# A change to a kernel

A Trainium2 kernel in Tile. Each change is traced through the code before it is run; then its result is given, and at the end why.

## The inputs

From the reference program:

~~~python
D_MODEL = 1024
BATCH = 1
SEQ = 1024
DEPTH = 1
HYENA_WIDTH = D_MODEL // 2
ATTN_WIDTH = D_MODEL - HYENA_WIDTH
ATTN_HEAD_DIM = 64
ATTN_HEADS = ATTN_WIDTH // (2 * ATTN_HEAD_DIM)
IN_WIDTH = 3 * HYENA_WIDTH + 3 * ATTN_WIDTH
FILTER_EMB_DIM = 33
FILTER_ORDER = 64
FILTER_TARGET = 1e-2
FILTER_FAST_DECAY_PCT = 0.3
FILTER_SLOW_DECAY_PCT = 1.5
D_FF = 4 * D_MODEL
ROPE_THETA = 10000.0
Q_BLOCK = 128
NORM_EPS = 1e-6
SUBLN_EPS = 1e-5
kernel_name = 'hybrid_hyena_diffattn_encoder_block'
F32 = jnp.float32
_first_inputs = setup_inputs
_narrow_inputs = setup_inputs
~~~

The reference program's inputs, by name, type and shape:

~~~text
x: float32 [1, 1024, 1024]
attn_pre_gain: float32 [1, 1024]
attn_post_gain: float32 [1, 1024]
w_in: float32 [1, 1024, 3072]
conv_w: float32 [1, 3, 1536]
conv_b: float32 [1, 1536]
filt_w1: float32 [1, 33, 64]
filt_b1: float32 [1, 64]
filt_w2: float32 [1, 64, 64]
filt_b2: float32 [1, 64]
filt_w3: float32 [1, 64, 64]
filt_b3: float32 [1, 64]
filt_w4: float32 [1, 64, 1024]
filt_freq: float32 [1, 64]
filt_bias: float32 [1, 512]
lam_q1: float32 [1, 64]
lam_k1: float32 [1, 64]
lam_q2: float32 [1, 64]
lam_k2: float32 [1, 64]
subln_gain: float32 [1, 128]
w_out: float32 [1, 1024, 1024]
mlp_pre_gain: float32 [1, 1024]
mlp_post_gain: float32 [1, 1024]
w_up: float32 [1, 1024, 4096]
w_down: float32 [1, 4096, 1024]
~~~

## The kernel

This version passes the check below. Parts that the changes do not touch are left out, as marked.

~~~python
import math
from contextlib import ExitStack
import concourse.bass as bass
import concourse.tile as tile
from concourse import mybir
from concourse.masks import make_identity
from concourse._compat import with_exitstack
F32 = mybir.dt.float32
F32R = mybir.dt.float32r
I32 = mybir.dt.int32
AF = mybir.ActivationFunctionType
ALU = mybir.AluOpType
AX = mybir.AxisListType
PSUM = bass.MemoryType.PSUM
P = 128
D = 1024
L = 1024
KT = D // P
HW = 512
NH = 4
DH = 64
NF = 32
EPS = 1e-6
SUB_EPS = 1e-5
DEPTH = 1
MIX0 = (0,)
MIX = (1, 2)
HP = 100
ORDER = (4, 8, "mlp", 5, 9, "s0", 6, 10, "s1", 7, 11)
LAG = 2
STK = 2
SPLIT = 0
VSTEP = {i: (2 * i, 2 * i + 1) for i in range(4)}
PSTEP = (6, 8, 10, 12, 14, 16, 18, 20)
LAG2 = 4
LAM_INIT = 0.8 - 0.6 * math.exp(0.0)
MAGIC = 12582912.0
PI_LO = 3.1415925
# ... lines 39 to 42 left out
def encoder_block(ctx, tc, a, out):
    nc = tc.nc
    mm = nc.tensor.matmul
    act = nc.scalar.activation
    V = nc.vector
    G = nc.gpsimd
    cp = ctx.enter_context(tc.tile_pool(name="cp", bufs=1))
    sm = ctx.enter_context(tc.tile_pool(name="sm", bufs=4))
    S = ctx.enter_context(tc.tile_pool(name="S", bufs=1))
    psum = {}
    def psum_phase(n, **bufs):
        if "ctx" in psum:
            psum["ctx"].__exit__(None, None, None)
        psum["ctx"] = tc.tile_pool(name=f"ps{n}", bufs=1, space=PSUM, reuse_waits="tile")
        psum["pool"] = psum["ctx"].__enter__()
        psum["bufs"] = bufs
    psum_phase(0, b2=2, b1=4)
    NBUF = {"A": 32, "B": 12, "W": 6, "T": 8, "U": 6}
    def slot(tag, shape, dt, name):
        return S.tile(shape, dt, tag=tag, bufs=NBUF[tag], name=name)
    def bank(name, tag="b1"):
        return psum["pool"].tile([P, 512], F32, tag=tag, bufs=psum["bufs"][tag], name=name)
    def bank2(name):
        return psum["pool"].tile([P, 1024], F32, tag="b2", bufs=psum["bufs"]["b2"], name=name)
    def f32(t):
        return t.bitcast(F32)
    def rsqrt(v, n, name):
        r = sm.tile([P, n], F32, tag="rs_r", name=name + "_r")
        h = sm.tile([P, n], F32, tag="rs_h", name=name + "_h")
        t = sm.tile([P, n], F32, tag="rs_t", name=name + "_t")
        V.tensor_scalar(out=r.bitcast(I32), in0=v.bitcast(I32), scalar1=-0.5, scalar2=1597463007.0,
                        op0=ALU.mult, op1=ALU.add)
        V.tensor_scalar(out=h, in0=v, scalar1=-0.5, scalar2=None, op0=ALU.mult)
        for _ in range(3):
            V.tensor_tensor(out=t, in0=r, in1=r, op=ALU.mult)
            V.tensor_tensor(out=t, in0=t, in1=h, op=ALU.mult)
            V.scalar_tensor_tensor(out=r, in0=t, scalar=1.5, in1=r, op0=ALU.add, op1=ALU.mult)
        return r
    def mean_rstd(ssq, n, name):
        v = sm.tile([P, n], F32, tag="rs_v", name=name + "_v")
        r = sm.tile([P, n], F32, tag="rs_r", name=name + "_r")
        t = sm.tile([P, n], F32, tag="rs_t", name=name + "_t")
        act(out=t, in_=ssq, func=AF.Sqrt, scale=1.0 / D, bias=eps_t)
        V.tensor_scalar(out=v, in0=ssq, scalar1=-0.5 / D, scalar2=-0.5 * EPS, op0=ALU.mult, op1=ALU.add)
        V.reciprocal(out=r, in_=t)
        if n == 1:
            V.scalar_tensor_tensor(out=t, in0=r, scalar=v, in1=r, op0=ALU.mult, op1=ALU.mult)
        else:
            V.tensor_tensor(out=t, in0=r, in1=r, op=ALU.mult)
            V.tensor_tensor(out=t, in0=t, in1=v, op=ALU.mult)
        V.scalar_tensor_tensor(out=r, in0=t, scalar=1.5, in1=r, op0=ALU.add, op1=ALU.mult)
        return r
    eps_t = cp.tile([P, 1], F32, name="eps_t")
    V.memset(eps_t, EPS)
    warm = cp.tile([P, 1], F32, name="warm")
    act(out=warm, in_=eps_t, func=AF.Sqrt)
    ident = cp.tile([P, P], F32, name="ident")
    make_identity(nc, ident)
    ones = cp.tile([P, 1], F32, name="ones")
    V.memset(ones, 1.0)
# ... lines 103 to 105 left out
    def load_x(i):
        xt = slot("T", [P, D], F32, f"x{i}")
        nc.sync.dma_start(out=xt, in_=xv[i // 2, i % 2])
        xs.append(xt)
    for i in range(4):
        load_x(i)
# ... lines 112 to 115 left out
    def load_rows():
        nc.sync.dma_start(out=rows[8:44], in_=a["conv_w"].rearrange("o w (k p) -> (o w k) p", p=P))
        nc.sync.dma_start(out=rows[44:56], in_=a["conv_b"].rearrange("o (k p) -> (o k) p", p=P))
        nc.sync.dma_start(out=rows[56:57], in_=a["subln_gain"])
        for n, nm in enumerate(("filt_b1", "filt_b2", "filt_b3", "filt_freq")):
            nc.sync.dma_start(out=rows[57 + n:58 + n].rearrange("o (g f) -> o g f", g=2),
                              in_=a[nm].rearrange("(o g) f -> o g f", g=1).broadcast_to([1, 2, 64]))
    cols = cp.tile([P, 64], F32, name="cols")
    sub8 = cp.tile([P, 1], F32, name="sub8")
    gcols = cp.tile([P, 8], F32, name="gcols")
    def load_cols(t, to):
        n = t.shape[0]
        colp = bank("colp")
        nc.tensor.transpose(out=colp[:, 0:n], in_=t, identity=ident[0:n, 0:n])
        V.tensor_copy(out=to, in_=colp[:, 0:n])
    def pre_gain(k):
        return gcols[:, k:k + 1]
    def conv_w(w, c):
        return cols[:, 8 + w * 12 + c:9 + w * 12 + c]
    def conv_b(c):
        return cols[:, 44 + c:45 + c]
    def col_raw(w, c, name, tag="W"):
        raw = slot(tag, [P, KT, P], F32, name + "_raw")
        nc.sync.dma_start(out=raw, in_=w.rearrange("(k p) n -> p k n", p=P)[:, :, c * P:(c + 1) * P])
        return raw
    def col_split(raw, name, tag="W"):
        return col_split_as(raw, name, tag, [P, KT, P])
    def col_split_as(raw, name, tag, shape):
        hi = slot(tag, shape, F32R, name + "_hi")
        act(out=hi, in_=raw, func=AF.Copy)
        lo = slot(tag, shape, F32R, name + "_lo")
        G.tensor_tensor(out=lo, in0=raw, in1=f32(hi), op=ALU.subtract)
        return hi, lo
    def col_weights(w, c, name, tag="W"):
        return col_split(col_raw(w, c, name, tag), name, tag)
    wcols = {}
    pj = {}
    def project_k(c, hf, k):
        if c not in pj:
            if c not in wcols:
                wcols[c] = col_weights(a["w_in"][0], c, f"wi{c}")
            pj[c] = bank2(f"pj{c}")
        hi, lo = wcols[c]
        for n, (w, s) in enumerate(((hi, 0), (hi, 1), (lo, 0))):
            mm(out=pj[c][:, hf * 512:hf * 512 + 512], lhsT=w[:, k, :], rhs=hT[k][s][hf],
               start=(k == 0 and n == 0), stop=(k == KT - 1 and n == 2))
    def project(c):
        if c not in pj:
            for hf in range(2):
                for k in range(KT):
                    project_k(c, hf, k)
        return pj[c]
    hT = [[[None, None] for _ in range(2)] for _ in range(KT)]
    ssq = cp.tile([P, 8], F32, name="ssq")
    xn = {}
    def square(i):
        xn[i] = slot("U" if i < 4 else "B", [P, D], F32, f"xn{i}")
        act(out=xn[i], in_=xs[i], func=AF.Square, accum_out=ssq[:, i:i + 1])
    def normalize(i0, n):
        r = mean_rstd(ssq[:, i0:i0 + n], n, f"n1_{i0}")
        for i in range(n):
            V.tensor_scalar(out=xn[i0 + i], in0=xs[i0 + i], scalar1=r[:, i:i + 1], scalar2=None, op0=ALU.mult)
    def norm_t(hf, k):
        tp = bank(f"n1t{hf}_{k}")
        for i in range(4):
            nc.tensor.transpose(out=tp[:, i * P:(i + 1) * P], in_=xn[4 * hf + i][:, k * P:(k + 1) * P], identity=ident)
        hi = slot("A", [P, 512], F32R, f"hT{k}_{hf}_0")
        lo = slot("A", [P, 512], F32R, f"hT{k}_{hf}_1")
        act(out=hi, in_=tp, func=AF.Identity, scale=pre_gain(k))
        V.scalar_tensor_tensor(out=lo, in0=tp, scalar=pre_gain(k), in1=f32(hi), op0=ALU.mult, op1=ALU.subtract)
        hT[k][0][hf], hT[k][1][hf] = hi, lo
    E = mybir.EngineType
    with tc.manual_schedule(engines={E.PE, E.Activation, E.DVE, E.Pool}):
# ... lines 189 to 199 left out
        wcols[4] = col_split(raws[4], "wi4")
# ... lines 201 to 227 left out
        wcols[9] = col_split(raws[9], "wi9", "B")
        for k in range(KT):
            project_k(8, 1, k)
    def short_conv(c, tag, name):
        pt = project(c)
        o = slot(tag, [P, L], F32, name)
        act(out=o, in_=pt, func=AF.Identity, scale=conv_w(1, c), bias=conv_b(c))
        for (w, od, id_, n) in ((0, 256, 0, 768), (0, 1, 768, 255), (2, 0, 256, 768), (2, 768, 1, 255)):
            V.scalar_tensor_tensor(out=o[:, od:od + n], in0=pt[:, id_:id_ + n], scalar=conv_w(w, c),
                                   in1=o[:, od:od + n], op0=ALU.mult, op1=ALU.add)
        return o
    g_dram = [[tc.dram_tile([P, 2, 512], F32, name=f"gd{u}_{m}") for m in range(2)] for u in range(4)]
    q_dram = [[tc.dram_tile([P, 2, 512], F32, name=f"pq{u}_{m}") for m in range(2)] for u in range(4)]
    fwd_cache = {}
    def load_fwd(kt, name):
        ts = []
        for j in range(4):
            t = slot("B", [P, 2, 2, 2, P], F32R, f"fw{name}{kt}_{j}")
            G.dma_start(out=t.rearrange("p a b c k -> p (a b c k)"), in_=a["c_fwd"][kt, j])
            ts.append(t)
        return ts
    def dft(pt, col, fw, cs, rhs):
        n = 0
        for rt in range(2):
            for (s, o) in ((0, 0), (0, 1), (1, 0)):
                mm(out=pt[:, col:col + 256], lhsT=fw[:, rt, cs, s, :], rhs=rhs(o, rt),
                   start=(n == 0), stop=(n == 5))
                n += 1
    def copy_bank(pt, name):
        t = slot("T", [P, 512], F32, name)
        nc.scalar.copy(out=t, in_=pt)
        return t
    def slots_of(b0, b2, b1, b3, o1, o3, name):
# ... lines 261 to 263 left out
        V.tensor_tensor(out=e[:, 0, :], in0=b0, in1=b2s, op=ALU.add)
        V.tensor_tensor(out=e[:, 1, :], in0=b0, in1=b2s, op=ALU.subtract)
        b3s = copy_bank(b3, f"b3{name}")
        V.tensor_tensor(out=o[:, 0, :], in0=b1, in1=b3s, op=ALU.add)
# ... lines 268 to 274 left out
        X = [slot("T", [P, 2, 512], F32, f"X{m}{name}") for m in range(2)]
# ... lines 276 to 279 left out
    def filter_mlp():
# ... lines 281 to 292 left out
        for n in range(3):
# ... lines 294 to 304 left out
            h = cp.tile([P, 512], F32, tag="gb2", name=f"h{n}") if n == 2 else slot("B", [P, 512], F32, f"h{n}")
            act(out=h, in_=ag, func=AF.Sin)
        h3 = h
        w4sd = cp.tile([P, 2, HW], F32, tag="gb1", name="w4sd")
        V.tensor_tensor(out=w4sd[:, 0, :], in0=w4[:, 0, :], in1=w4[:, 1, :], op=ALU.add)
        V.tensor_tensor(out=w4sd[:, 1, :], in0=w4[:, 0, :], in1=w4[:, 1, :], op=ALU.subtract)
        return h3, w4sd
    def filter_spectrum(hf):
# ... lines 313 to 334 left out
        for kt in range(2):
            fw = load_fwd(kt, f"g{hf}")
            def pair(j, cs, name):
                pt = bank(name)
                dft(pt, 0, fw[j], cs, lambda o, rt: hsd[j][o][:, rt, 0, :])
                dft(pt, 256, fw[j], 1 - cs, lambda o, rt: hsd[j][o][:, rt, 1, :])
                return pt
# ... lines 342 to 348 left out
            X = slots_of(b0, b2, b1, b3, o1, o3, nm)
            for m in range(2):
                nc.sync.dma_start(out=g_dram[2 * kt + hf][m], in_=X[m])
    def conv_unit(kt, hf, fw, uv):
        u = 2 * kt + hf
        c0 = hf * 256
        nm = f"u{hf}{kt}"
# ... lines 356 to 361 left out
        X = slots_of(bs[0], bs[2], bs[1], bs[3], None, None, nm)
        Y = []
# ... lines 364 to 379 left out
        V.tensor_tensor(out=ab[:, 0, :], in0=y0, in1=y1, op=ALU.add)
        V.tensor_tensor(out=ab[:, 1, :], in0=y2, in1=y3, op=ALU.add)
        V.tensor_tensor(out=df[:, 0, :], in0=y0, in1=y1, op=ALU.subtract)
        V.tensor_tensor(out=df[:, 1, 0:256], in0=y3[:, 256:512], in1=y2[:, 256:512], op=ALU.subtract)
        V.tensor_tensor(out=df[:, 1, 256:512], in0=y2[:, 0:256], in1=y3[:, 0:256], op=ALU.subtract)
# ... lines 385 to 417 left out
    def rotary(t, hd):
        pt = project(12 + 4 * t + hd)
        nm = f"r{t}{hd}"
# ... lines 421 to 426 left out
        V.tensor_tensor(out=x_, in0=x_, in1=rope[0], op=ALU.mult)
        V.tensor_tensor(out=y_, in0=y_, in1=rope[1], op=ALU.mult)
        V.tensor_tensor(out=x_, in0=x_, in1=y_, op=ALU.add)
        hi, lo = y_.bitcast(F32R), x_.bitcast(F32R)
        act(out=hi, in_=x_, func=AF.Copy)
        G.tensor_tensor(out=lo, in0=x_, in1=y_, op=ALU.subtract)
        nc.sync.dma_start(out=qk_dram[t][hd][0:4:3], in_=f32(hi))
        nc.sync.dma_start(out=qk_dram[t][hd][1:3], in_=f32(lo))
    fw = None
    for hd in range(NH):
        if hd % 2 == 0:
            fw = load_fwd(hd // 2, "u")
# ... lines 439 to 442 left out
    for c in range(4):
        o = short_conv(c, "U", f"x0_{c}")
        nc.sync.dma_start(out=x0_dram[c], in_=o)
    vv = {}
    def v_weights(pr):
        ws = []
        for kh in range(2):
            nm = f"wv{pr}{kh}"
            raw = slot("B", [P, 4, 256], F32, nm + "_raw")
            nc.sync.dma_start(out=raw, in_=a["w_in"][0].rearrange("(k p) n -> p k n", p=P)[:, 4 * kh:4 * kh + 4, 2560 + pr * 256:2816 + pr * 256])
            ws.append(col_split_as(raw, nm, "B", [P, 4, 256]))
        return ws
    def v_tile(pr, ws, i, pt, col):
        hf, q0 = i // 4, (i % 4) * P
        n = 0
        for k in range(KT):
            for (s, o) in ((0, 0), (1, 0), (0, 1)):
                mm(out=pt[:, col:col + 256], lhsT=hT[k][s][hf][:, q0:q0 + P], rhs=ws[k // 4][o][:, k % 4, :],
                   start=(n == 0), stop=(n == 3 * KT - 1))
                n += 1
    def v_split(pr, i, n, pt):
        if (pr, i // 4) not in vv:
            vv[pr, i // 4] = [slot("B", [P, 4, 256], F32R, f"v{pr}{i // 4}_{s}") for s in range(2)]
        dst = [t[:, i % 4:i % 4 + n, :].rearrange("p i e -> p (i e)") for t in vv[pr, i // 4]]
        act(out=dst[0], in_=pt[:, 0:256 * n], func=AF.Copy)
        V.tensor_tensor(out=dst[1], in0=pt[:, 0:256 * n], in1=f32(dst[0]), op=ALU.subtract)
    wv = [v_weights(0)]
    for i in range(0, 8, 2):
        pt = bank(f"v0_{i}")
        for e in range(2):
            v_tile(0, wv[0], i + e, pt, 256 * e)
        v_split(0, i, 2, pt)
    wv.append(v_weights(1))
    ycat = [[[None, None] for _ in range(2)] for _ in range(8)]
    def ycat_tile(c):
        for hf in range(2):
            for s in range(2):
                ycat[c][hf][s] = slot("A", [P, 512], F32R, f"yc{c}_{hf}{s}")
    inv = {}
    def inverse(j, hf):
        if hf == 0:
            for kt in range(2):
                t = slot("T", [P, 2, 2, 256], F32R, f"inv{j}{kt}")
                G.dma_start(out=t.rearrange("p s o r -> p (s o r)"), in_=a["c_inv"][kt, j])
                inv[j, kt] = t
        pqs = {}
        for kt in range(2):
            raw = slot("A", [P, 512], F32, f"pqr{j}{hf}{kt}")
            nc.sync.dma_start(out=raw, in_=q_dram[2 * kt + hf][j % 2][:, j // 2, :])
            hi = slot("A", [P, 512], F32R, f"pqh{hf}{kt}{j}")
            act(out=hi, in_=raw, func=AF.Copy)
            lo = slot("A", [P, 512], F32R, f"pql{hf}{kt}{j}")
            V.tensor_tensor(out=lo, in0=raw, in1=f32(hi), op=ALU.subtract)
            pqs[kt] = (hi, lo)
        xg = slot("A", [P, 2, 256], F32, f"xg{j}{hf}")
        for cc in range(2):
            nc.sync.dma_start(out=xg[:, cc], in_=x0_dram[2 * hf + cc][:, j * 256:j * 256 + 256])
        th, jj = j // 2, j % 2
        pt = bank(f"iv{hf}{j}", "x")
        for cc in range(2):
            n = 0
            for kt in range(2):
                for cs in range(2):
                    for (s, o) in ((0, 0), (0, 1), (1, 0)):
                        mm(out=pt[:, cc * 256:cc * 256 + 256],
                           lhsT=pqs[kt][s][:, cs * 256 + cc * P:cs * 256 + cc * P + P],
                           rhs=inv[j, kt][:, cs, o, :], start=(n == 0), stop=(n == 11))
                        n += 1
        for cc in range(2):
            c = 2 * hf + cc
            V.scalar_tensor_tensor(out=xg[:, cc, :], in0=pt[:, cc * 256:cc * 256 + 256], scalar=1.0 / 1024.0,
                                   in1=xg[:, cc, :], op0=ALU.mult, op1=ALU.mult)
            d0, d1 = (ycat[c][th][s][:, jj * 256:jj * 256 + 256] for s in range(2))
            act(out=d0, in_=xg[:, cc, :], func=AF.Copy)
            G.tensor_tensor(out=d1, in0=xg[:, cc, :], in1=f32(d0), op=ALU.subtract)
    lamv = slot("B", [P, 4, DH], F32, "lamv")
    for n, nm in enumerate(("lam_q1", "lam_k1", "lam_q2", "lam_k2")):
        nc.sync.dma_start(out=lamv[:, n, :], in_=a[nm].broadcast_to([P, DH]))
    lsum = cp.tile([P, 2], F32, name="lsum")
    lprod = slot("B", [P, 2, DH], F32, "lprod")
    for n in range(2):
        V.tensor_tensor(out=lprod[:, n, :], in0=lamv[:, 2 * n, :], in1=lamv[:, 2 * n + 1, :], op=ALU.mult)
    V.tensor_reduce(out=lsum, in_=lprod, axis=AX.X, op=ALU.add)
    lexp = cp.tile([P, 2], F32, name="lexp")
    act(out=lexp, in_=lsum, func=AF.Exp)
    nlam = cp.tile([P, 1], F32, name="nlam")
    V.tensor_tensor(out=nlam, in0=lexp[:, 1:2], in1=lexp[:, 0:1], op=ALU.subtract)
    V.tensor_scalar(out=nlam, in0=nlam, scalar1=LAM_INIT, scalar2=None, op0=ALU.subtract)
    stacks = {}
    def load_stacks(hd):
        even = hd % 2 == 0
        for c in range(2):
            q = slot("W" if even else "T", [P, L], F32R, f"stQ{hd}{c}")
            k = slot("W" if even else "B", [P, L], F32R, f"stK{hd}{c}")
            G.dma_start(out=q, in_=qk_dram[0][hd][2 * c:2 * c + 2])
            G.dma_start(out=k, in_=qk_dram[1][hd][3 * c:3 * c + 1].broadcast_to([2, DH, L]))
            stacks[hd, "Q", c], stacks[hd, "K", c] = q, k
        k = slot("W" if even else "B", [P, L], F32R, f"stk{hd}")
        G.dma_start(out=k, in_=qk_dram[1][hd][1:3])
        stacks[hd, "k"] = k
    soft = {}
    def scores(hd, qt):
        hf, q0 = qt // 4, (qt % 4) * P
        nm = f"{hd}_{qt}"
        if qt == 0:
            soft[hd, "r0"] = sm.tile([P, 8], F32, tag="r0s", name=f"r0s{hd}")
        r0 = soft[hd, "r0"][:, qt:qt + 1]
        nmax = sm.tile([P, 2], F32, tag="nmax", name="nm" + nm)
        r1 = sm.tile([P, 2], F32, tag="r1", name="r1" + nm)
        pp = []
        with tc.high_priority(offset=HP):
            for c in range(2):
                sp = bank2(f"s{c}_{nm}")
                for kh in range(2):
                    ks = slice(kh * 512, kh * 512 + 512)
                    qs = slice(hf * 512 + q0, hf * 512 + q0 + P)
                    mm(out=sp[:, ks], lhsT=stacks[hd, "Q", c][:, qs], rhs=stacks[hd, "K", c][:, ks], start=True, stop=False)
                    mm(out=sp[:, ks], lhsT=stacks[hd, "Q", c][64 * c:64 * c + 64, qs], rhs=stacks[hd, "k"][64 * c:64 * c + 64, ks],
                       start=False, stop=True)
                V.tensor_reduce(out=nmax[:, c:c + 1], in_=sp, axis=AX.X, op=ALU.max, negate=True)
                pc = slot("U", [P, L], F32, f"p{c}_{nm}")
                act(out=pc, in_=sp, func=AF.Exp, bias=nmax[:, c:c + 1], accum_out=r0 if c == 0 else r1[:, 0:1])
                pp.append(pc)
        V.reciprocal(out=r1[:, 1:2], in_=r1[:, 0:1])
        V.scalar_tensor_tensor(out=r1[:, 1:2], in0=r1[:, 1:2], scalar=nlam, in1=r0, op0=ALU.mult, op1=ALU.mult)
        soft[hd, qt] = (pp, r1)
    def mix(hd, qt):
        pp, r1 = soft[hd, qt]
        mode = MIX0[qt % len(MIX0)] if hd == 0 else MIX[qt % len(MIX)]
        if mode == 0:
            V.scalar_tensor_tensor(out=pp[0], in0=pp[1], scalar=r1[:, 1:2], in1=pp[0], op0=ALU.mult, op1=ALU.add)
        else:
            if mode == 1:
                act(out=pp[1], in_=pp[1], func=AF.Copy, scale=r1[:, 1:2])
            else:
                G.tensor_tensor(out=pp[1], in0=pp[1], in1=r1[:, 1:2].broadcast_to([P, L]), op=ALU.mult)
            G.tensor_tensor(out=pp[0], in0=pp[0], in1=pp[1], op=ALU.add)
    def weights_t(hd, qt):
        hf, qq, q2 = qt // 4, (qt // 2) % 2, qt % 2
        nm = f"{hd}_{qt}"
        pp, r1 = soft[hd, qt]
        if not SPLIT:
            mix(hd, qt)
        if qt % 2 == 0:
            soft[hd, "wt"] = [[slot("T", [P, 4, 256], F32R, f"wt{nm}{s}{g}") for s in range(2)] for g in range(2)]
        wt = soft[hd, "wt"]
        for g in range(2):
            tp = bank(f"wtp{nm}{g}", "t")
            for i in range(4):
                nc.tensor.transpose(out=tp[:, i * P:(i + 1) * P], in_=pp[0][:, (4 * g + i) * P:(4 * g + i + 1) * P], identity=ident)
            tv = tp.rearrange("p (i q) -> p i q", i=4)
            dst = [wt[g][s][:, :, q2 * P:q2 * P + P] for s in range(2)]
            act(out=dst[0], in_=tv, func=AF.Copy)
            V.tensor_tensor(out=dst[1], in0=tv, in1=f32(dst[0]), op=ALU.subtract)
        if q2 == 0:
            return
        if qt % 4 == 1:
            soft[hd, hf, "o"] = cp.tile([P, 2, 512], F32, tag=f"gb{1 + hf}", name=f"os{hd}{hf}")
        osb = soft[hd, hf, "o"]
        op = bank(f"o{hd}{hf}{qq}", "o")
        n = 0
        for k in range(8):
            for (s, o) in ((0, 0), (0, 1), (1, 0)):
                mm(out=op[:, 0:256], lhsT=vv[hd // 2, k // 4][s][:, k % 4, (hd % 2) * P:(hd % 2) * P + P], rhs=wt[k // 4][o][:, k % 4, :], start=(n == 0), stop=(n == 23))
                n += 1
        act(out=osb[:, 0, qq * 256:qq * 256 + 256], in_=op[:, 0:256], func=AF.Copy)
        act(out=osb[:, 1, qq * 256:qq * 256 + 256], in_=op[:, 0:256], func=AF.Square)
    def sublayer_norm(hd, halves):
        n = 4 * len(halves)
        nm = f"sl{hd}{halves[0]}"
        sp = bank("q" + nm, "x")
        v = sm.tile([P, n], F32, tag="rs_v", name="v" + nm)
        for h_, hf in enumerate(halves):
            osb = soft[hd, hf, "o"]
            for i in range(4):
                mm(out=sp[:, 4 * h_ + i:4 * h_ + i + 1], lhsT=osb[:, 1, i * P:(i + 1) * P], rhs=ones, start=True, stop=True)
        r0s = soft[hd, "r0"][:, 4 * halves[0]:4 * halves[0] + n]
        V.scalar_tensor_tensor(out=v, in0=r0s, scalar=SUB_EPS, in1=r0s, op0=ALU.mult, op1=ALU.mult)
        V.scalar_tensor_tensor(out=v, in0=sp[:, 0:n], scalar=1.0 / P, in1=v, op0=ALU.mult, op1=ALU.add)
        r = rsqrt(v, n, nm)
        for h_, hf in enumerate(halves):
            osb = soft[hd, hf, "o"]
            bp = bank(f"b{nm}{hf}", "x")
            for i in range(4):
                mm(out=bp[:, i * P:(i + 1) * P], lhsT=r[:, 4 * h_ + i:4 * h_ + i + 1].broadcast_to([P, P]), rhs=ident,
                   start=True, stop=True)
            V.scalar_tensor_tensor(out=osb[:, 1, :], in0=osb[:, 0, :], scalar=sub8, in1=bp, op0=ALU.mult, op1=ALU.mult)
            if hf == 0:
                ycat_tile(4 + hd)
            yd = ycat[4 + hd][hf]
            act(out=yd[0], in_=osb[:, 1, :], func=AF.Copy)
            G.tensor_tensor(out=yd[1], in0=osb[:, 1, :], in1=f32(yd[0]), op=ALU.subtract)
    wo = []
    def out_weights(k):
        tag = "BBBTUUUB"[k]
        hi = slot(tag, [P, D], F32R, f"wo_hi{k}")
        lo = slot(tag, [P, D], F32R, f"wo_lo{k}")
        for h_ in range(2):
            sl = slice(h_ * 512, h_ * 512 + 512)
            raw = sm.tile([P, 512], F32, tag="gr", bufs=2, name=f"wo_raw{k}{h_}")
            nc.sync.dma_start(out=raw, in_=a["w_out"][0, k * P:(k + 1) * P, sl])
            act(out=hi[:, sl], in_=raw, func=AF.Copy)
            G.tensor_tensor(out=lo[:, sl], in0=raw, in1=f32(hi[:, sl]), op=ALU.subtract)
        wo.append((hi, lo))
    psum_phase(1, b2=2, t=2, o=1, x=1)
    load_stacks(0)
    pieces = [(j, hf) for j in range(4) for hf in range(2)]
    todo, mixes = [], []
    for hd in range(NH):
        for qt in range(8):
            scores(hd, qt)
            if SPLIT and mixes:
                mix(*mixes.pop(0))
            if len(todo) >= DEPTH:
                weights_t(*todo.pop(0))
            todo.append((hd, qt))
            mixes.append((hd, qt))
            if hd == 0 and qt in VSTEP:
                pt = bank(f"v1_{qt}", "x")
                for n, i in enumerate(VSTEP[qt]):
                    v_tile(1, wv[1], i, pt, 256 * n)
                v_split(1, VSTEP[qt][0], len(VSTEP[qt]), pt)
            if hd == 0 and qt == 5:
                for c in range(4):
                    ycat_tile(c)
            if qt == 2 and hd > 0:
                sublayer_norm(hd - 1, (0, 1))
            if qt == 6 and hd == NH - 1:
                sublayer_norm(hd, (0,))
            if (8 * hd + qt) in PSTEP:
                inverse(*pieces.pop(0))
            if qt == STK and hd + 1 < NH:
                load_stacks(hd + 1)
            if hd == NH - 1 and qt >= 4:
                out_weights(qt - 4)
    assert not pieces
    if SPLIT:
        mix(*mixes.pop(0))
    for t_ in todo:
        weights_t(*t_)
    for k in range(4, KT):
        out_weights(k)
    sublayer_norm(NH - 1, (1,))
    gb1 = cp.tile([P, D], F32, tag="gb1", name="gb1")
    nc.sync.dma_start(out=gb1, in_=a["attn_post_gain"].broadcast_to([P, D]))
    gb2 = cp.tile([P, D], F32, tag="gb2", name="gb2")
# ... lines 689 to 692 left out
    for i in range(8):
        hf = i // 4
        q0 = (i % 4) * P
        if i % 4 == 0:
            if hf == 0:
                for pr in range(4):
                    ts = [slot("T" if pr < 3 else "B", [P, 2, 512], F32R, f"h2T{hf}{pr}{s}") for s in range(2)]
                    for e in range(2):
                        h2T[hf][2 * pr + e] = [t[:, e, :] for t in ts]
            else:
                for k in range(KT):
                    h2T[hf][k] = [slot("A", [P, 512], F32R, f"h2T{hf}{k}{s}") for s in range(2)]
        if i >= 6:
            wcols["up", i - 6] = col_weights(a["w_up"][0], i - 6, f"wu{i - 6}")
        pt = bank2(f"mix{i}")
        for c in range(8):
            for n, (s, o) in enumerate(((0, 0), (0, 1), (1, 0))):
                for mh in range(2):
                    sl = slice(mh * 512, mh * 512 + 512)
                    mm(out=pt[:, sl], lhsT=ycat[c][hf][s][:, q0:q0 + P], rhs=wo[c][o][:, sl],
                       start=(c == 0 and n == 0), stop=(c == 7 and n == 2))
        xt = slot("W", [P, D], F32, f"xr{i}")
        nc.sync.dma_start(out=xt, in_=xv[i // 2, i % 2])
        t = slot("B", [P, D], F32, f"mt{i}")
        sq = sm.tile([P, 2], F32, tag="sq", name=f"sq{i}")
        act(out=t, in_=pt, func=AF.Square, accum_out=sq[:, 0:1])
        r = mean_rstd(sq[:, 0:1], 1, f"pn{i}")
        V.tensor_tensor(out=t, in0=pt, in1=gb1, op=ALU.mult)
        V.scalar_tensor_tensor(out=xt, in0=t, scalar=r, in1=xt, op0=ALU.mult, op1=ALU.add)
        nc.sync.dma_start(out=x1_dram[i], in_=xt)
        act(out=t, in_=xt, func=AF.Square, accum_out=sq[:, 1:2])
        r = mean_rstd(sq[:, 1:2], 1, f"n2{i}")
        V.tensor_tensor(out=t, in0=xt, in1=gb2, op=ALU.mult)
        V.tensor_scalar(out=t, in0=t, scalar1=r, scalar2=None, op0=ALU.mult)
        for g in range(2):
            tp = bank(f"n2t{i}{g}")
            for k in range(4):
                nc.tensor.transpose(out=tp[:, k * P:(k + 1) * P], in_=t[:, (4 * g + k) * P:(4 * g + k + 1) * P], identity=ident)
            for k in range(4):
                tv = tp[:, k * P:(k + 1) * P]
                dst = [h2T[hf][4 * g + k][s][:, q0:q0 + P] for s in range(2)]
                act(out=dst[0], in_=tv, func=AF.Copy)
                V.tensor_tensor(out=dst[1], in0=tv, in1=f32(dst[0]), op=ALU.subtract)
    gb3 = cp.tile([P, D], F32, tag="gb1", name="gb3")
    nc.sync.dma_start(out=gb3, in_=a["mlp_post_gain"].broadcast_to([P, D]))
    yacc = [[slot("A", [P, 512], F32, f"ya{i}{mh}") for mh in range(2)] for i in range(8)]
    NC = NF // 4
    for c in range(NC):
        wd, gs = [], []
        for ft in range(4):
            f = 4 * c + ft
            hi, lo = wcols["up", f] if f < 2 else col_weights(a["w_up"][0], f, f"wu{f}")
            pt = bank2(f"up{f}")
            gt = [slot("B", [P, L], F32R, f"g{f}_{s}") for s in range(2)]
            for hf in range(2):
                sl = slice(hf * 512, hf * 512 + 512)
                for k in range(KT):
                    for n, (w, s) in enumerate(((hi, 0), (hi, 1), (lo, 0))):
                        mm(out=pt[:, sl], lhsT=w[:, k, :], rhs=h2T[hf][k][s],
                           start=(k == 0 and n == 0), stop=(k == KT - 1 and n == 2))
                gr = sm.tile([P, 512], F32, tag="gr", bufs=2, name=f"gr{f}{hf}")
                act(out=gr, in_=pt[:, sl], func=AF.Relu)
                V.tensor_tensor(out=gr, in0=pt[:, sl], in1=gr, op=ALU.mult)
                act(out=gt[0][:, sl], in_=gr, func=AF.Copy)
                V.tensor_tensor(out=gt[1][:, sl], in0=gr, in1=f32(gt[0][:, sl]), op=ALU.subtract)
            gs.append(gt)
            raw = slot("U", [P, D], F32, f"wd_raw{f}")
            nc.sync.dma_start(out=raw, in_=a["w_down"][0, f * P:(f + 1) * P, :])
            tag = "BTUU"[ft]
            wh = slot(tag, [P, D], F32R, f"wd_hi{f}")
            act(out=wh, in_=raw, func=AF.Copy)
            wl = slot(tag, [P, D], F32R, f"wd_lo{f}")
            G.tensor_tensor(out=wl, in0=raw, in1=f32(wh), op=ALU.subtract)
            wd.append((wh, wl))
        for i in range(8):
            q0 = i * P
            pd = [bank(f"dn{c}_{i}_{mh}") for mh in range(2)]
            order = [(ft, n, mh) for ft in range(4) for n in range(3) for mh in range(2)]
            if c == NC - 1 and i == 7:
                order.sort(key=lambda o_: o_[2])
            for ft, n, mh in order:
                if True:
                    s, o = ((0, 0), (0, 1), (1, 0))[n]
                    if True:
                        mm(out=pd[mh], lhsT=gs[ft][s][:, q0:q0 + P], rhs=wd[ft][o][:, mh * 512:mh * 512 + 512],
                           start=(ft == 0 and n == 0), stop=(ft == 3 and n == 2))
            for mh in range(2):
                ys = yacc[i][mh]
                if c == 0:
                    nc.scalar.copy(out=ys, in_=pd[mh])
                else:
                    V.tensor_tensor(out=ys, in0=pd[mh], in1=ys, op=ALU.add)
            if c == NC - 1:
                xt = slot("W", [P, D], F32, f"xo{i}")
                nc.sync.dma_start(out=xt, in_=x1_dram[i])
                t = slot("W", [P, D], F32, f"ot{i}")
                sq = sm.tile([P, 2], F32, tag="sq", name=f"so{i}")
                for mh in range(2):
                    act(out=t[:, mh * 512:mh * 512 + 512], in_=yacc[i][mh], func=AF.Square, accum_out=sq[:, mh:mh + 1])
                V.tensor_tensor(out=sq[:, 0:1], in0=sq[:, 0:1], in1=sq[:, 1:2], op=ALU.add)
                for mh in range(2):
                    sl = slice(mh * 512, mh * 512 + 512)
                    eng = V if i == 7 and mh == 1 else G
                    eng.tensor_tensor(out=t[:, sl], in0=yacc[i][mh], in1=gb3[:, sl], op=ALU.mult)
                r = mean_rstd(sq[:, 0:1], 1, f"on{i}")
                for mh in range(2):
                    sl = slice(mh * 512, mh * 512 + 512)
                    V.scalar_tensor_tensor(out=xt[:, sl], in0=t[:, sl], scalar=r, in1=xt[:, sl], op0=ALU.mult, op1=ALU.add)
                    nc.sync.dma_start(out=ov[i // 2, i % 2][:, sl], in_=xt[:, sl])
    psum["ctx"].__exit__(None, None, None)
def _round12(x):
    import numpy as np
    u = np.ascontiguousarray(x, np.float32).view(np.uint32).astype(np.uint64)
    u = (u + 0x7FF + ((u >> 12) & 1)) & ~np.uint64(0xFFF)
    return u.astype(np.uint32).view(np.float32)
# ... lines 808 to 817 left out
        for cs, m in enumerate((np.cos(ang), np.sin(ang))):
# ... lines 819 to 843 left out
_INS = ["x", "attn_pre_gain", "attn_post_gain", "w_in", "conv_w", "conv_b", "filt_w1", "filt_b1", "filt_w2", "filt_b2",
        "filt_w3", "filt_b3", "filt_w4", "filt_freq", "filt_bias", "lam_q1", "lam_k1", "lam_q2", "lam_k2", "subln_gain",
        "w_out", "mlp_pre_gain", "mlp_post_gain", "w_up", "w_down"]
def kernel(**inputs):
# ... lines 848 to 854 left out
    for name, v in host.items():
        arrays[f"in_{name}_dram"] = v
        args[name] = nc.dram_tensor(f"in_{name}_dram", v.shape, mybir.dt.from_np(v.dtype), kind="ExternalInput").ap()
    out = nc.dram_tensor("out_0_dram", (1, L, D), F32, kind="ExternalOutput").ap()
# ... lines 859 to 863 left out
~~~

## The check

Each version is built for the chip and then run in the instruction-level simulator with its race detector on. The run must end, and the outputs must be finite and agree with the reference within bounds. A version can fail by a data race, a semaphore race, a deadlock, NaN or inf, wrong values, a read of memory that it has not written, or a refusal by the build. The simulator fills memory that was never written with NaN and refuses most reads of bytes that still belong to an earlier tile. Tile gives a tile its slot at its first write; tiles of one tag take their slots in the order in which the code first writes them, while other ready work may be reordered; a deadlock over slots is found when the kernel is built.

## Change 1, to the kernel above

~~~diff
--- before.py
+++ after.py
@@ -28,10 +28,12 @@
 HP = 100
 ORDER = (4, 8, "mlp", 5, 9, "s0", 6, 10, "s1", 7, 11)
 LAG = 2
-STK = 2
-SPLIT = 0
+STK = 3
+LATE = 0
+ET = mybir.EngineType
+MAN = {ET.PE, ET.Activation, ET.DVE, ET.Pool}
 VSTEP = {i: (2 * i, 2 * i + 1) for i in range(4)}
-PSTEP = (6, 8, 10, 12, 14, 16, 18, 20)
+PSTEP = (7, 9, 11, 13, 15, 17, 19, 21)
 LAG2 = 4
 LAM_INIT = 0.8 - 0.6 * math.exp(0.0)
 MAGIC = 12582912.0
@@ -73,10 +75,14 @@
         V.tensor_scalar(out=r.bitcast(I32), in0=v.bitcast(I32), scalar1=-0.5, scalar2=1597463007.0,
                         op0=ALU.mult, op1=ALU.add)
         V.tensor_scalar(out=h, in0=v, scalar1=-0.5, scalar2=None, op0=ALU.mult)
+        yield
         for _ in range(3):
             V.tensor_tensor(out=t, in0=r, in1=r, op=ALU.mult)
+            yield
             V.tensor_tensor(out=t, in0=t, in1=h, op=ALU.mult)
+            yield
             V.scalar_tensor_tensor(out=r, in0=t, scalar=1.5, in1=r, op0=ALU.add, op1=ALU.mult)
+            yield
         return r
     def mean_rstd(ssq, n, name):
         v = sm.tile([P, n], F32, tag="rs_v", name=name + "_v")
@@ -479,24 +485,30 @@
             for s in range(2):
                 ycat[c][hf][s] = slot("A", [P, 512], F32R, f"yc{c}_{hf}{s}")
     inv = {}
-    def inverse(j, hf):
+    pqs = {}
+    def inverse_load(j, hf):
         if hf == 0:
             for kt in range(2):
                 t = slot("T", [P, 2, 2, 256], F32R, f"inv{j}{kt}")
                 G.dma_start(out=t.rearrange("p s o r -> p (s o r)"), in_=a["c_inv"][kt, j])
                 inv[j, kt] = t
-        pqs = {}
         for kt in range(2):
             raw = slot("A", [P, 512], F32, f"pqr{j}{hf}{kt}")
             nc.sync.dma_start(out=raw, in_=q_dram[2 * kt + hf][j % 2][:, j // 2, :])
             hi = slot("A", [P, 512], F32R, f"pqh{hf}{kt}{j}")
-            act(out=hi, in_=raw, func=AF.Copy)
             lo = slot("A", [P, 512], F32R, f"pql{hf}{kt}{j}")
-            V.tensor_tensor(out=lo, in0=raw, in1=f32(hi), op=ALU.subtract)
-            pqs[kt] = (hi, lo)
+            pqs[j, hf, kt] = (hi, lo, raw)
         xg = slot("A", [P, 2, 256], F32, f"xg{j}{hf}")
         for cc in range(2):
             nc.sync.dma_start(out=xg[:, cc], in_=x0_dram[2 * hf + cc][:, j * 256:j * 256 + 256])
+        pqs[j, hf] = xg
+    def inverse_split(j, hf):
+        for kt in range(2):
+            hi, lo, raw = pqs[j, hf, kt]
+            act(out=hi, in_=raw, func=AF.Copy)
+            V.tensor_tensor(out=lo, in0=raw, in1=f32(hi), op=ALU.subtract)
+    def inverse(j, hf):
+        xg = pqs[j, hf]
         th, jj = j // 2, j % 2
         pt = bank(f"iv{hf}{j}", "x")
         for cc in range(2):
@@ -505,13 +517,14 @@
                 for cs in range(2):
                     for (s, o) in ((0, 0), (0, 1), (1, 0)):
                         mm(out=pt[:, cc * 256:cc * 256 + 256],
-                           lhsT=pqs[kt][s][:, cs * 256 + cc * P:cs * 256 + cc * P + P],
+                           lhsT=pqs[j, hf, kt][s][:, cs * 256 + cc * P:cs * 256 + cc * P + P],
                            rhs=inv[j, kt][:, cs, o, :], start=(n == 0), stop=(n == 11))
                         n += 1
         for cc in range(2):
-            c = 2 * hf + cc
             V.scalar_tensor_tensor(out=xg[:, cc, :], in0=pt[:, cc * 256:cc * 256 + 256], scalar=1.0 / 1024.0,
                                    in1=xg[:, cc, :], op0=ALU.mult, op1=ALU.mult)
+        for cc in range(2):
+            c = 2 * hf + cc
             d0, d1 = (ycat[c][th][s][:, jj * 256:jj * 256 + 256] for s in range(2))
             act(out=d0, in_=xg[:, cc, :], func=AF.Copy)
             G.tensor_tensor(out=d1, in0=xg[:, cc, :], in1=f32(d0), op=ALU.subtract)
@@ -541,69 +554,75 @@
         G.dma_start(out=k, in_=qk_dram[1][hd][1:3])
         stacks[hd, "k"] = k
     soft = {}
-    def scores(hd, qt):
+    def score(n, c):
+        hd, qt = divmod(n, 8)
         hf, q0 = qt // 4, (qt % 4) * P
         nm = f"{hd}_{qt}"
-        if qt == 0:
-            soft[hd, "r0"] = sm.tile([P, 8], F32, tag="r0s", name=f"r0s{hd}")
-        r0 = soft[hd, "r0"][:, qt:qt + 1]
-        nmax = sm.tile([P, 2], F32, tag="nmax", name="nm" + nm)
-        r1 = sm.tile([P, 2], F32, tag="r1", name="r1" + nm)
-        pp = []
-        with tc.high_priority(offset=HP):
-            for c in range(2):
-                sp = bank2(f"s{c}_{nm}")
-                for kh in range(2):
-                    ks = slice(kh * 512, kh * 512 + 512)
-                    qs = slice(hf * 512 + q0, hf * 512 + q0 + P)
-                    mm(out=sp[:, ks], lhsT=stacks[hd, "Q", c][:, qs], rhs=stacks[hd, "K", c][:, ks], start=True, stop=False)
-                    mm(out=sp[:, ks], lhsT=stacks[hd, "Q", c][64 * c:64 * c + 64, qs], rhs=stacks[hd, "k"][64 * c:64 * c + 64, ks],
-                       start=False, stop=True)
-                V.tensor_reduce(out=nmax[:, c:c + 1], in_=sp, axis=AX.X, op=ALU.max, negate=True)
-                pc = slot("U", [P, L], F32, f"p{c}_{nm}")
-                act(out=pc, in_=sp, func=AF.Exp, bias=nmax[:, c:c + 1], accum_out=r0 if c == 0 else r1[:, 0:1])
-                pp.append(pc)
+        if c == 0:
+            if qt == 0:
+                soft[hd, "r0"] = sm.tile([P, 8], F32, tag="r0s", name=f"r0s{hd}")
+            soft["m", n] = sm.tile([P, 2], F32, tag="nmax", name="nm" + nm)
+            soft["r", n] = sm.tile([P, 2], F32, tag="r1", name="r1" + nm)
+            soft["p", n] = []
+        nmax = soft["m", n]
+        sp = bank2(f"s{c}_{nm}")
+        for kh in range(2):
+            ks = slice(kh * 512, kh * 512 + 512)
+            qs = slice(hf * 512 + q0, hf * 512 + q0 + P)
+            mm(out=sp[:, ks], lhsT=stacks[hd, "Q", c][:, qs], rhs=stacks[hd, "K", c][:, ks], start=True, stop=False)
+            mm(out=sp[:, ks], lhsT=stacks[hd, "Q", c][64 * c:64 * c + 64, qs], rhs=stacks[hd, "k"][64 * c:64 * c + 64, ks],
+               start=False, stop=True)
+        V.tensor_reduce(out=nmax[:, c:c + 1], in_=sp, axis=AX.X, op=ALU.max, negate=True)
+        pc = slot("U", [P, L], F32, f"p{c}_{nm}")
+        act(out=pc, in_=sp, func=AF.Exp, bias=nmax[:, c:c + 1],
+            accum_out=soft[hd, "r0"][:, qt:qt + 1] if c == 0 else soft["r", n][:, 0:1])
+        soft["p", n].append(pc)
+    def ratio(n):
+        hd, qt = divmod(n, 8)
+        r1 = soft["r", n]
         V.reciprocal(out=r1[:, 1:2], in_=r1[:, 0:1])
-        V.scalar_tensor_tensor(out=r1[:, 1:2], in0=r1[:, 1:2], scalar=nlam, in1=r0, op0=ALU.mult, op1=ALU.mult)
-        soft[hd, qt] = (pp, r1)
-    def mix(hd, qt):
-        pp, r1 = soft[hd, qt]
-        mode = MIX0[qt % len(MIX0)] if hd == 0 else MIX[qt % len(MIX)]
-        if mode == 0:
+        V.scalar_tensor_tensor(out=r1[:, 1:2], in0=r1[:, 1:2], scalar=nlam, in1=soft[hd, "r0"][:, qt:qt + 1],
+                               op0=ALU.mult, op1=ALU.mult)
+    def mode(n):
+        return MIX0[n % len(MIX0)] if n < 8 else MIX[n % len(MIX)]
+    def mix(n):
+        pp, r1 = soft["p", n], soft["r", n]
+        if mode(n) == 0:
             V.scalar_tensor_tensor(out=pp[0], in0=pp[1], scalar=r1[:, 1:2], in1=pp[0], op0=ALU.mult, op1=ALU.add)
         else:
-            if mode == 1:
+            if mode(n) == 1:
                 act(out=pp[1], in_=pp[1], func=AF.Copy, scale=r1[:, 1:2])
             else:
                 G.tensor_tensor(out=pp[1], in0=pp[1], in1=r1[:, 1:2].broadcast_to([P, L]), op=ALU.mult)
             G.tensor_tensor(out=pp[0], in0=pp[0], in1=pp[1], op=ALU.add)
-    def weights_t(hd, qt):
-        hf, qq, q2 = qt // 4, (qt // 2) % 2, qt % 2
-        nm = f"{hd}_{qt}"
-        pp, r1 = soft[hd, qt]
-        if not SPLIT:
-            mix(hd, qt)
-        if qt % 2 == 0:
-            soft[hd, "wt"] = [[slot("T", [P, 4, 256], F32R, f"wt{nm}{s}{g}") for s in range(2)] for g in range(2)]
-        wt = soft[hd, "wt"]
+    def weights_t(n):
+        q2 = n % 2
+        if q2 == 0:
+            soft["wt", n // 2] = [[slot("T", [P, 4, 256], F32R, f"wt{n}{s}{g}") for s in range(2)] for g in range(2)]
+        wt = soft["wt", n // 2]
+        tps = []
         for g in range(2):
-            tp = bank(f"wtp{nm}{g}", "t")
+            tp = bank(f"wtp{n}{g}", "t")
             for i in range(4):
-                nc.tensor.transpose(out=tp[:, i * P:(i + 1) * P], in_=pp[0][:, (4 * g + i) * P:(4 * g + i + 1) * P], identity=ident)
-            tv = tp.rearrange("p (i q) -> p i q", i=4)
+                nc.tensor.transpose(out=tp[:, i * P:(i + 1) * P], in_=soft["p", n][0][:, (4 * g + i) * P:(4 * g + i + 1) * P], identity=ident)
+            tps.append(tp)
+        for g in range(2):
+            tv = tps[g].rearrange("p (i q) -> p i q", i=4)
             dst = [wt[g][s][:, :, q2 * P:q2 * P + P] for s in range(2)]
             act(out=dst[0], in_=tv, func=AF.Copy)
             V.tensor_tensor(out=dst[1], in0=tv, in1=f32(dst[0]), op=ALU.subtract)
-        if q2 == 0:
-            return
-        if qt % 4 == 1:
+    def values(m):
+        hd, hf, qq = m // 4, (m // 2) % 2, m % 2
+        wt = soft["wt", m]
+        if qq == 0:
             soft[hd, hf, "o"] = cp.tile([P, 2, 512], F32, tag=f"gb{1 + hf}", name=f"os{hd}{hf}")
         osb = soft[hd, hf, "o"]
         op = bank(f"o{hd}{hf}{qq}", "o")
         n = 0
         for k in range(8):
             for (s, o) in ((0, 0), (0, 1), (1, 0)):
-                mm(out=op[:, 0:256], lhsT=vv[hd // 2, k // 4][s][:, k % 4, (hd % 2) * P:(hd % 2) * P + P], rhs=wt[k // 4][o][:, k % 4, :], start=(n == 0), stop=(n == 23))
+                mm(out=op[:, 0:256], lhsT=vv[hd // 2, k // 4][s][:, k % 4, (hd % 2) * P:(hd % 2) * P + P],
+                   rhs=wt[k // 4][o][:, k % 4, :], start=(n == 0), stop=(n == 23))
                 n += 1
         act(out=osb[:, 0, qq * 256:qq * 256 + 256], in_=op[:, 0:256], func=AF.Copy)
         act(out=osb[:, 1, qq * 256:qq * 256 + 256], in_=op[:, 0:256], func=AF.Square)
@@ -618,8 +637,10 @@
                 mm(out=sp[:, 4 * h_ + i:4 * h_ + i + 1], lhsT=osb[:, 1, i * P:(i + 1) * P], rhs=ones, start=True, stop=True)
         r0s = soft[hd, "r0"][:, 4 * halves[0]:4 * halves[0] + n]
         V.scalar_tensor_tensor(out=v, in0=r0s, scalar=SUB_EPS, in1=r0s, op0=ALU.mult, op1=ALU.mult)
+        yield
         V.scalar_tensor_tensor(out=v, in0=sp[:, 0:n], scalar=1.0 / P, in1=v, op0=ALU.mult, op1=ALU.add)
-        r = rsqrt(v, n, nm)
+        yield
+        r = yield from rsqrt(v, n, nm)
         for h_, hf in enumerate(halves):
             osb = soft[hd, hf, "o"]
             bp = bank(f"b{nm}{hf}", "x")
@@ -632,6 +653,7 @@
             yd = ycat[4 + hd][hf]
             act(out=yd[0], in_=osb[:, 1, :], func=AF.Copy)
             G.tensor_tensor(out=yd[1], in0=osb[:, 1, :], in1=f32(yd[0]), op=ALU.subtract)
+            yield
     wo = []
     def out_weights(k):
         tag = "BBBTUUUB"[k]
@@ -645,44 +667,70 @@
             G.tensor_tensor(out=lo[:, sl], in0=raw, in1=f32(hi[:, sl]), op=ALU.subtract)
         wo.append((hi, lo))
     psum_phase(1, b2=2, t=2, o=1, x=1)
+    pieces = [(j, hf) for j in range(4) for hf in range(2)]
+    slow = []
+    def tick(k=1):
+        for _ in range(k):
+            if slow:
+                try:
+                    next(slow[0])
+                except StopIteration:
+                    slow.pop(0)
     load_stacks(0)
-    pieces = [(j, hf) for j in range(4) for hf in range(2)]
-    todo, mixes = [], []
-    for hd in range(NH):
-        for qt in range(8):
-            scores(hd, qt)
-            if SPLIT and mixes:
-                mix(*mixes.pop(0))
-            if len(todo) >= DEPTH:
-                weights_t(*todo.pop(0))
-            todo.append((hd, qt))
-            mixes.append((hd, qt))
-            if hd == 0 and qt in VSTEP:
-                pt = bank(f"v1_{qt}", "x")
-                for n, i in enumerate(VSTEP[qt]):
-                    v_tile(1, wv[1], i, pt, 256 * n)
-                v_split(1, VSTEP[qt][0], len(VSTEP[qt]), pt)
-            if hd == 0 and qt == 5:
+    NQ = 8 * NH
+    with tc.manual_schedule(engines=MAN):
+        for n in range(NQ + 3):
+            if n < NQ:
+                score(n, 0)
+                tick()
+                score(n, 1)
+                tick()
+            if n == 32:
+                tick(20)
+            if n % 2 == 0 and n >= 4:
+                values(n // 2 - 2)
+                tick()
+            if n < NQ and not LATE:
+                ratio(n)
+                mix(n)
+            if 0 <= n - 2 < NQ:
+                weights_t(n - 2)
+                tick()
+            if n < NQ and LATE:
+                ratio(n)
+                mix(n)
+            if n < 4:
+                pt = bank(f"v1_{n}", "x")
+                for e in range(2):
+                    v_tile(1, wv[1], 2 * n + e, pt, 256 * e)
+                v_split(1, 2 * n, 2, pt)
+            if n in (STK, 8 + STK, 16 + STK):
+                load_stacks(n // 8 + 1)
+            if n == 5:
                 for c in range(4):
                     ycat_tile(c)
-            if qt == 2 and hd > 0:
-                sublayer_norm(hd - 1, (0, 1))
-            if qt == 6 and hd == NH - 1:
-                sublayer_norm(hd, (0,))
-            if (8 * hd + qt) in PSTEP:
-                inverse(*pieces.pop(0))
-            if qt == STK and hd + 1 < NH:
-                load_stacks(hd + 1)
-            if hd == NH - 1 and qt >= 4:
-                out_weights(qt - 4)
-    assert not pieces
-    if SPLIT:
-        mix(*mixes.pop(0))
-    for t_ in todo:
-        weights_t(*t_)
+            if n in PSTEP:
+                i = PSTEP.index(n)
+                if i == 0:
+                    inverse_load(*pieces[0])
+                    inverse_split(*pieces[0])
+                inverse(*pieces[i])
+            if n + 1 in PSTEP and n + 1 != PSTEP[0]:
+                inverse_split(*pieces[PSTEP.index(n + 1)])
+            if n + 2 in PSTEP and n + 2 != PSTEP[0]:
+                inverse_load(*pieces[PSTEP.index(n + 2)])
+            if n % 8 == 2 and n >= 10:
+                slow.append(sublayer_norm(n // 8 - 1, (0, 1) if n < 32 else (1,)))
+            if n == 30:
+                slow.append(sublayer_norm(NH - 1, (0,)))
+            if n >= 27 and n - 27 < 4:
+                out_weights(n - 27)
+            tick()
+        values(NQ // 2 - 1)
     for k in range(4, KT):
         out_weights(k)
-    sublayer_norm(NH - 1, (1,))
+    for _ in sublayer_norm(NH - 1, (1,)):
+        pass
     gb1 = cp.tile([P, D], F32, tag="gb1", name="gb1")
     nc.sync.dma_start(out=gb1, in_=a["attn_post_gain"].broadcast_to([P, D]))
     gb2 = cp.tile([P, D], F32, tag="gb2", name="gb2")
~~~

### Trace

1. Hunks in order.
   - Constants: `STK` 2→3, `LATE = 0`, `MAN` lists PE, Activation, DVE and Pool, and `PSTEP` shifts to 7, 9, …, 21.
   - `rsqrt` becomes a generator with ten yields, on `rs_r`, `rs_h`, `rs_t`.
   - `inverse` splits into `inverse_load` (tags T, A), `inverse_split` and `inverse` (bank `x`).
   - `scores` becomes `score(n, c)` (bank `b2`, tag U), plus `ratio` and `mix`.
   - `weights_t` keeps T and bank `t`. `values(m)` takes bank `o` and the `cp` tags `gb1`/`gb2`.
   - `sublayer_norm` becomes a generator (banks `x`, A tiles).
   - The driver runs under `tc.manual_schedule(engines=MAN)` for n = 0..34, with `slow` and `tick`. Then come `values(15)` and the last norm.

2. `rsqrt` callers. Is it called anywhere as a plain function? In the printed code only `sublayer_norm` calls it, now as `r = yield from rsqrt(v, n, nm)`. `mean_rstd` is separate and unchanged. This closes on those lines.

3. Inverse pipeline. At n=7, `i == 0` loads and splits piece 0, then runs it. Piece 1 (n=9) is loaded at n=7 and split at n=8. A middle piece, (1,0), has PSTEP 11: it is loaded at n=9 after `inverse(*pieces[1])`, split at n=10 and used at n=11. The last, piece 7, is loaded at n=19, split at n=20 and used at n=21. Every `pqs[j, hf, kt]` is written before use. `inv[j, kt]` is set on hf=0 and reused on hf=1.

4. T slots, 8 in all. `wt` for pair 0 at n=2 takes 4. `stQ1` at n=3 takes 2. Pair 1 at n=4 needs 4: 2 are free and 2 come from pair 0, whose last reader `values(0)` stands earlier in n=4. At n=7 `inv0` takes 2: 4+2+2 = 8. `inv1` at n=9 follows the last `inv0` reader in code. No circular need there.

5. A slots, 32. One piece holds 7 tiles (two raw, two hi, two lo, `xg`). After n=7 at most about one piece lives at a time, beside 16 `ycat` tiles and 4 per finished head. At n=19 that is 16+4+7 = 27. This fits.

6. Bank `x`, one slot. The norm's `sp` is written in its first step and last read by `in0=sp[:, 0:n]` in its second. Started at the end of n=10, the second step is the first tick of n=11, ahead of `inverse` at n=11. Each `bp` is written and read inside a single step. No `x` user has to be passed by a later one.

7. `values` readiness. `values(n//2-2)` at n=4 reads pair 0, written by `weights_t(0)` at n=2 and `weights_t(1)` at n=3. At n=34 it is m=15, whose `weights_t(31)` ran at n=33. Then the trailing `values(NQ // 2 - 1)` runs m=15 a second time: qq=1, the same `osb`, the same numbers written again. This is redundant, not wrong by itself.

8. The generator appended at n=34 is `sublayer_norm(3, (1,))`. One tick runs it to its first yield, and a fresh one is then run in full after the loop. The abandoned part wrote only `sp` and `v`; it did not overwrite `osb[:, 1, :]`. The repeat therefore still reads squares. Whether repeated tile names matter is not shown.

9. The `os` tiles. `cp` has `bufs=1`, so tag `gb1` has a single slot. `os{hd}0` is made in `values(4*hd)` and first written by `act(out=osb[:, 0, ...])`. For hd=1 this is m=4, so n=12. Is `os00` finished by then in program order? Its last accessors sit in the half loop of `sublayer_norm(0, (0, 1))`: the DVE write to `osb[:, 1, :]`, then `act(out=yd[0], in_=osb[:, 1, :])` and the Pool subtract.

10. Tick count. That generator is appended at n=10 (`n % 8 == 2 and n >= 10`).
    - The end tick of n=10 makes 1.
    - n=11 gives two after the scores, one after `weights_t` and one at the end: 5 in all. n is odd, so no `values` tick.
    - At n=12 the two score ticks make 7. `values(4)` follows.

11. Steps needed. Two yields come before `rsqrt`, then one after its seed and nine in its three Newton rounds: 12 yields. The half-0 body runs in the 13th `next`, and half 1 in the 14th. After 7 ticks the generator stands in the second Newton round. So every half-0 access of `os00` is emitted after `values(4)`.

12. Consequence. The first ACT write of `os10` needs the only `gb1` slot. The slot frees only when all accessors of `os00` have run, and among them is the ACT copy into `yd[0]`, which comes later in the code. `MAN` holds Activation to the written order, and the Trainium skill page on PSUM says ScalarE queues are strict FIFO. ACT would wait for an instruction behind itself.

13. Does the passing code avoid this? There `weights_t(1, 1)` also precedes `sublayer_norm(0, (0, 1))` in the code, at qt=2. But that stretch is not under `manual_schedule`, so the norm's ready work may move ahead of the waiting write. The new block removes that freedom on exactly the engines involved. `tick(20)` guards only n=32, too late for n=12, 20 and 28.

14. Same question for `gb2`. `os11` is first written in `values(6)` at n=16. Ticks after n=12's two score ticks: `values`, `weights_t` and end give 10, and n=13 gives 14. The half-1 body is emitted by then, so `gb2` closes. Only `gb1` is circular.

15. Could an earlier fault intervene? The omitted parts (in constants, conv_unit, filter_mlp, filter_spectrum, kernel, rotary and slots_of, among others) are not visible, and the diff does not touch the left-out lines. Matmul shapes, operands and engines in the moved code are unchanged. The `gb1` cycle is fixed by the emitted order, so it is met while the build allocates slots, before any simulated value exists. The duplicate `values(15)` ranks far below it. Forecast: the build finds a slot deadlock at `values(4)`.

Verdict before the run: it deadlocks (chance of passing: 6 in 100).

### Result

The version deadlocked.

~~~text
DeadlockException: Deadlock detected!
Tile wo_raw10_5244 (needed by I-5245, InstDMACopy from kernel.py::665) is waiting for a slot of tag 'gr' of pool 'sm' (bufs=2); all of that tag's slots are held by wo_raw00_5161, wo_raw01_5165.
Tile os10_4021 (needed by I-4047, InstActivation from kernel.py::627) is waiting for a slot of tag 'gb1' of pool 'cp' (bufs=1); all of that tag's slots are held by os00_3406.
Tile xr1_5835 (needed by I-5836, InstDMACopy from kernel.py::763) is waiting for a slot of tag 'W' of pool 'S' (bufs=6); all of that tag's slots are held by stK20_3949, stK21_3953, stQ20_3948, stQ21_3952, stk2_3956, xr0_5733.
Tile wtp110_4102 (needed by I-4103, InstMatmult from kernel.py::607) is waiting for a slot of tag 't' of pool 'ps1' (bufs=2); all of that tag's slots are held by wtp100_4058, wtp101_4063.
If the tiles on a line above must be live at the same time, raise bufs= for their tag or give some of them another tag.
  line 907, in kernel: with tile.TileContext(nc, schedule_with_timeline_sim=True) as tc:
~~~

## Trying a fix

Steps 9 to 12 found it: `os10` waits for the one `gb1` slot of `cp`, held by `os00`, because `values(4)` comes after 7 of the 13 ticks needed. The `gr`, `t` and `W` lines are likely knock-on waits. n=20 and n=28 repeat it; only n=32 has a drain.

~~~diff
--- before.py
+++ after.py
@@ -686,5 +686,5 @@
                 score(n, 1)
                 tick()
-            if n == 32:
+            if n == 32 or n % 8 == 4:
                 tick(20)
             if n % 2 == 0 and n >= 4:
~~~

At n=12, 20 and 28 the drain emits both norm halves before `values` takes `gb1`; at n=4 `slow` is empty. Bank `x` stays nested, and while the inverse pieces run A reaches about 16+8+7=31 of 32 in code order. One inversion remains: at n=29 `wo_lo2` is a thirteenth B tile while the head 3 stacks live. Pool waits there, but the `score(31, 0)` and `score(31, 1)` matmuls that free them need no Pool work that stands behind that write. The repeated `values(15)` looks harmless. Chance of passing: 80 in 100.

The patched version passed the check.

The pass confirms the cause: one changed condition removed the cycle on `gb1`. The patch cures the fault. Steps 8 to 13 of the norm have to stand ahead of `values` for `gb1`; `tick(20)` also runs the 14th, so all that remains of the norm is emitted in one place at n=12, 20 and 28. The thirteenth B tile at n=29 did not deadlock. Still there to mend is the second `values(15)` with the norm abandoned at n=34. The patched version was not run on a chip.

## Why change 1 failed

A tile in a tag with `bufs=1` may be first written only after the last access to the tile before it. On an engine held to the written order, such a write must not stand ahead of an access to the old tile on that engine, or of work there that such an access waits for. The printed code only suggests that `MAN` holds ACT so; the deadlock and the pass both fit it. Before the change, this stretch was outside `manual_schedule`, so the norm's ready work could move ahead.

On a chip. The build stops while the instructions are being ordered, so no program exists and nothing reaches a chip.

The trace in hindsight. The forecast was right. Steps 9 to 13 decided it, and they hold, with step 11's "every half-0 access" read as those of the half-0 body: the `sp` matmuls already read `os00` at n=10. The result supports step 12's reading of `MAN`. Step 7's duplicate `values(15)` and step 8's abandoned generator at n=34 remain in the patched version, and its pass shows that neither fails the check. Step 15 noted the left-out parts, but the verdict did not rest on them.

To carry over. When work is moved into a manual order and a helper is spread over ticks, count the steps it gets before each first write into a tag whose slots are all taken, and check that no remaining access to the old tile stands, or waits for work that stands, behind that write on an engine held to the order. A later access on another engine can be safe, as with `wo_lo2` at n=29.
